# A change to a kernel

A Trainium2 kernel in raw Bass. Each change is traced through the code before it is run; then its result is given, and at the end why.

## The inputs

From the reference program:

~~~python
D_MODEL = 1024
BATCH = 1
SEQ = 256
DEPTH = 2
N_HEADS_MLA = 8
MLA_QK_NOPE = 64
MLA_QK_ROPE = 32
MLA_V = 64
MLA_Q_RANK = 768
MLA_KV_RANK = 256
MLA_QK = MLA_QK_NOPE + MLA_QK_ROPE
N_HEADS_SB = 8
SB_HEAD = 64
N_HEADS_MOBA = 8
MOBA_HEAD = 64
MOBA_BLOCK = 256
MOBA_TOPK = 3
MOBA_Q_CHUNK = 32
Q_BLOCK = 128
ROPE_THETA = 500000.0
PARTIAL_ROPE_DIM = MOBA_HEAD // 4
D_FF = 4 * D_MODEL
N_BRANCH = 3
EPS = 1e-6
NEG_INF = -1e30
W_MLA = N_HEADS_MLA * MLA_V
W_SB = N_HEADS_SB * SB_HEAD
W_MOBA = N_HEADS_MOBA * MOBA_HEAD
IN_SPLITS = (MLA_Q_RANK, MLA_KV_RANK, MLA_QK_ROPE, 3 * W_SB, 3 * W_MOBA, N_BRANCH * D_MODEL)
D_IN = sum(IN_SPLITS)
SPLIT_POINTS = [int(v) for v in np.cumsum(IN_SPLITS)[:-1]]
N_A_LAYERS = DEPTH // 2
N_B_LAYERS = DEPTH - N_A_LAYERS
N_DENSE = (DEPTH + 1) // 2
N_MOE = DEPTH // 2
ROPE_THETA_2 = 10000.0
LN_EPS = 1e-5
DN_ALPHA = (2.0 * DEPTH) ** 0.25
DN_BETA = (8.0 * DEPTH) ** -0.25
RET_HEADS = 4
RET_DK = D_MODEL // RET_HEADS
NSA_HEADS = 16
def setup_inputs(seed=0):
    out = dict(first_inputs(seed))
    for name, value in second_inputs(seed + 1).items():
        if name != "x":
            out[name + "_2"] = value
    return out
def setup_inputs(seed=0):
    import zlib
    import numpy as np
    out = dict(_drawn_inputs(seed))
    spreads = {}
    factors = {'norm1_g': 3.93,
     'q_norm_g': 8.0,
     'kv_norm_g': 8.0,
     'ret_gn_g_2': 17.796,
     'cmp_k_pe_2': 8.0,
     'cmp_k_w1_2': 2.858,
     'cmp_v_pe_2': 3.748}
    for name, (base, spread) in spreads.items():
        noise = np.random.default_rng([zlib.crc32(name.encode()), seed]).standard_normal(out[name].shape)
        drawn = base * np.exp(spread * noise) if base else spread * noise
        out[name] = __import__('jax').numpy.asarray(drawn.astype(out[name].dtype))
    for name, factor in factors.items():
        out[name] = (out[name] * factor).astype(out[name].dtype)
    return out
~~~

## The kernel

This version passes the check below. Parts that the changes do not touch are left out, as marked.

~~~python
from contextlib import ExitStack
import numpy as np
import concourse.bass as bass
from concourse import mybir
F32 = mybir.dt.float32
F32R = mybir.dt.float32r
BF16 = mybir.dt.bfloat16
I32 = mybir.dt.int32
ALU = mybir.AluOpType
ACT = mybir.ActivationFunctionType
AX = mybir.AxisListType.X
P = 128
S = 256
NT = S // P
D = 1024
DEPTH = 2
RING = 4
# ... lines 18 to 21 left out
USIZE = UROWS * UCOLS
# ... lines 23 to 39 left out
RELU2, SWIGLU, EXPERT = (512, 4, 1, 2), (256, 4, 2, 2), (512, 8, 1, 1)
CAP = 128
IDLE = (14, 4, 8)
ATT_UNITS, FF_UNITS = 88, 64
# ... lines 44 to 46 left out
def modulation_schedule():
    chunks, after, own = [(0, "b", i * 512, i * 512) for i in range(4)], [-2] * FIRST_MODS, [True] * FIRST_MODS
    for l in range(DEPTH):
        base = l * (ATT_UNITS + FF_UNITS)
# ... lines 51 to 58 left out
        after += [base + ATT_UNITS + 8 * n + 6 + 2 * i for n in range(len(rest)) for i in range(4)]
        own += [False] * (4 * len(rest))
    return chunks, after, own
MOD_CHUNKS, MOD_AFTER, MOD_OWN = modulation_schedule()
RAW_MODS = [m for m, own in enumerate(MOD_OWN) if not own]
OWN_MODS = [m for m, own in enumerate(MOD_OWN) if own and m >= FIRST_MODS]
# ... lines 65 to 70 stand in the diff
def mods_after(unit):
    return [m for m, after in enumerate(MOD_AFTER) if after == unit]
HEAD_GROUPS = [(0, 0, NH), (1, 0, NH // 2), (1, NH // 2, NH // 2)]
NSA_UNITS = [(name, int(i)) for name, i in (u.split(".") for u in (
    "kv0.0 kv0.1 kv0.2 kv0.3 q0.0 q0.1 q0.2 q0.3 q1.0 q1.1 v.0 q1.2 v.1 q1.3 v.2 kv1.0 v.3 kv1.1 k.0 kv1.2 k.1 kv1.3 k.2 "
    "gates.0 k.3 kv2.0 kv2.1 kv2.2 kv2.3").split())]
# ... lines 77 to 119 left out
class Counts:
    def __init__(self):
        self.n, self.loops = {}, []
        self.weave, self.pending = {}, None
    def at(self, name, more=0):
        v = self.n.get(name, 0) + more
        for reg, stride in self.loops:
            if stride.get(name):
                v = reg * stride[name] + v
        return v
    def add(self, name, k=1):
        self.n[name] = self.n.get(name, 0) + k
    def slot(self, ahead=0):
        k = self.n.get("unit", 0) + ahead
        v = k // RING
        for reg, stride in self.loops:
            assert stride.get("unit", 0) % RING == 0
            if stride.get("unit"):
                v = reg * (stride["unit"] // RING) + v
        return k % RING, v
    def raw_slot(self, ahead=0, size=RING, first=0):
        d = self.n.get("unit", 0) + ahead
        k = d + mods_through(d - 1) - first
# ... lines 143 to 145 left out
        for reg, stride in self.loops:
            assert stride.get("unit", 0) % size == 0
            if stride.get("unit"):
                v = reg * (stride["unit"] // size) + v
        return k % size, v
    def expert_slot(self, ahead=0):
        return self.raw_slot(ahead, EXPERT_RING, FIRST_EXPERT_RAW)
    def passed(self):
        unit = self.n["unit"] - 1
        pieces = self.weave.pop(unit, []) if not self.loops else []
        if self.pending is not None:
            pieces, self.pending = [self.pending] + pieces, None
        return pieces
    def parity(self, name):
        assert all(s.get(name, 0) % 2 == 0 for _, s in self.loops)
        return self.n.get(name, 0) % 2
class Silent:
    def _nothing(self, *a, **k):
        return self
    wait_ge = sem_inc = then_inc = drain = matmul = transpose = activation = dma_start = _nothing
# ... lines 166 to 168 left out
def loop(e, c, n, body):
    before, loops = dict(c.n), c.loops
    c.loops = []
    body(SILENT, 0)
    stride = {k: v - before.get(k, 0) for k, v in c.n.items() if v != before.get(k, 0)}
    c.n, c.loops = dict(before), loops
    if e is not SILENT:
        with e.Fori(0, n) as i:
            c.loops.append((i, stride))
            body(e, i)
            c.loops.pop()
    c.n = dict(before)
    if isinstance(n, int):
        for k, v in stride.items():
            c.add(k, n * v)
def program(nc, a, consts, decays, out):
    ctx = ExitStack()
    with ctx:
        def sb(name, shape, dt=F32):
            return ctx.enter_context(nc.sbuf_tensor(name, shape, dt))
        def sem(name):
            return ctx.enter_context(nc.semaphore(name))
        raw = sb("raw", [P, RING, USIZE])
        whi = sb("whi", [P, RING, USIZE], F32R)
        wlo = sb("wlo", [P, RING, USIZE], F32R)
# ... lines 194 to 223 left out
        gathered = [[sb(f"gathered_{part}{b}", [P, KB, P], F32R) for part in ("hi", "lo")] for b in range(2)]
        hidden_e = [sb(f"hidden_{part}", [P, 4, P], F32R) for part in ("hi", "lo")]
# ... lines 226 to 228 left out
        eh, el = (sb(f"out_{part}", [P, D], F32R)[:, :] for part in ("hi", "lo"))
        router_h, router_l = (sb(f"router_{part}", [P, KB, N_EXP], F32R)[:, :, :] for part in ("hi", "lo"))
        def k_(name):
            return const[:, CONST_AT[name][0]:CONST_AT[name][1]]
        ident = k_("ident")
        raw_ready = [sem(f"raw_ready{i}") for i in range(RING)]
# ... lines 235 to 240 stand in the diff
        evac_dve = sem("evac_dve")
        t_ready = sem("t_ready")
        t_hi = sem("t_hi")
        t_lo = sem("t_lo")
# ... lines 245 to 275 left out
        expert_raw = ([raw[:, (FIRST_EXPERT_RAW + i) % RING, :] for i in range(RING)] + [mod_b[:, i * USIZE:(i + 1) * USIZE] for i in range(3)]
# ... lines 277 to 337 left out
        cmp_a = route[:, 128:256].rearrange("p (t e f) -> p t e f", t=NT, e=N_EXP)
        cmp_b = route[:, 256:384].rearrange("p (t e f) -> p t e f", t=NT, e=N_EXP)
        rt = route[:, 384:512]
        def bank_order(n):
# ... lines 342 to 347 stand in the diff
                e.wait_ge(job_act, c.at("job_a", 1))
                e.wait_ge(job_dve, c.at("job_d", 1))
            def chunks_read(e):
                e.wait_ge(evac_act, c.at("chunk", 2))
# ... lines 352 to 355 left out
            def unit(e, lhs, tiles, k0, banks, width, first, last, blocks=UROWS, at=0):
                slot, _ = c.slot()
                e.wait_ge(split_hi, c.at("unit", 1))
                for t in range(tiles):
                    for j in range(blocks):
                        w = slice(j * USIZE // blocks, j * USIZE // blocks + width)
# ... lines 362 to 368 stand in the diff
                        mm = e.matmul(ps[0:lhs[2], banks[t], at:at + width], lhs[0][:, k0 + j, t * P:t * P + lhs[2]],
                                      wlo[:, slot, w], start=False, stop=last and j == blocks - 1)
                mm.then_inc(unit_used, 1)
                c.add("unit")
                for piece in c.passed():
                    piece(e)
            def half_unit(e, lhs, t, ahead, k0, bank, width, first, last, blocks=UROWS, at=0):
                slot, _ = c.slot(ahead)
                e.wait_ge(split_hi, c.at("unit", ahead + 1))
                for j in range(blocks):
                    w = slice(j * USIZE // blocks, j * USIZE // blocks + width)
# ... lines 380 to 386 stand in the diff
                                  start=False, stop=last and j == blocks - 1)
                return mm
            def by_tile(e, lhs, group, between={}, tell=False):
                for t in range(NT):
                    for i, (k0, banks, width, first, last, blocks, at) in enumerate(group):
                        for piece in between.get((t, i), ()):
                            piece(e)
                        mm = half_unit(e, lhs, t, i if t == 0 else 0, k0, banks[t], width, first, last, blocks, at)
# ... lines 395 to 416 left out
            def first_chunk(e, src, lhs, width=UCOLS):
# ... lines 418 to 421 left out
                by_tile(e, lhs, [(i * UROWS, (2 * side, 2 * side + 1), width, i == 0, i == 3, UROWS, 0) for i in range(4)],
# ... lines 423 to 431 left out
            def chunk(e, lhs, tiles, rows, width=UCOLS, k0=0):
# ... lines 433 to 435 left out
                for i in range(units_of(rows)):
                    unit(e, lhs, tiles, k0 + i * UROWS, (2 * side, 2 * side + 1), width, i == 0,
# ... lines 438 to 465 left out
            def sum_modulation(e):
                n = c.n.get("mod", 0)
# ... lines 468 to 628 left out
            def cmp_scores(e, t):
                for pair in range(NH):
                    at = (t * NH + pair) * 2 * N_CMP
                    mm = e.matmul(ps[:, 4, at:at + 2 * N_CMP], qT[:, pair, t * P:(t + 1) * P],
                                  kc[:, pair // 2].rearrange("p o n -> p (o n)"), start=True, stop=True)
# ... lines 634 to 663 left out
            def own_query_turns(first):
                def piece(e):
                    source(e)
                    for pair in range(first, first + 4, 2):
                        def fill(e, bank):
                            for j in range(2):
                                for t in range(NT):
                                    at = 1536 + (pair + j) * P
# ... lines 672 to 696 left out
            def step_in(e, lhs, kind, part, pieces={}):
                wide, _, _, tiles = kind
                if kind is SWIGLU:
                    for i in range(2):
                        unit(e, lhs, tiles, 4 * i, (0, 1), wide, i == 0, i == 1, 4, part * wide)
                elif kind is EXPERT:
                    for i in range(4):
                        unit(e, lhs, tiles, i * UROWS, (part,), UCOLS, i == 0, i == 3)
                        for piece in pieces.get(part * 4 + i, ()):
                            piece(e)
                else:
                    for i in (2 * part, 2 * part + 1):
# ... lines 709 to 715 left out
            def turn_hidden(e, kind):
                e.wait_ge(evac_dve, c.at("chunk", 2))
                if kind is RELU2:
# ... lines 719 to 741 left out
            def mlp(e, src, lhs, hid, width, kind):
                wide, _, pair, tiles = kind
                steps = width // wide
# ... lines 745 to 747 left out
                if kind is SWIGLU:
                    group = [(4 * i, (4, 5), wide, i == 0, i == 1, 4, part * wide) for part in range(2) for i in range(2)]
                else:
                    group = [(i * UROWS, (4, 5), UCOLS, i == 0, i == 3, UROWS, 0) for i in range(4)]
                by_tile(e, lhs, group, from_turns(src, 1 if kind is SWIGLU else 2))
                c.add("chunk")
                step(e, lhs, hid, kind, first=True)
                if kind is RELU2:
                    for _ in range(steps - 2):
                        step(e, lhs, hid, kind)
                else:
                    def body(e, i):
                        for _ in range(pair):
                            step(e, lhs, hid, kind)
                    for _ in range((steps - 2) % pair):
                        step(e, lhs, hid, kind)
                    loop(e, c, (steps - 2) // pair, body)
# ... lines 765 to 767 left out
            def layer(e, l):
                base = c.n.get("unit", 0)
                lat, X, Y = proj[:, :, 0:1056], (xh, xl, P), (yh, yl, P)
                def at(w, *pieces):
                    c.weave.setdefault(base + SIDE + w, []).extend(pieces)
# ... lines 773 to 823 left out
                for n in range(6 if l + 1 < DEPTH else 2):
                    at(ATT_UNITS - SIDE + 8 * n + 16, sum_modulation)
# ... lines 826 to 857 left out
                mlp(e, lambda t, b: work[:, t, b * P:(b + 1) * P], X, Y, D_FF, RELU2)
                c.add("chunk")
            def retention(e):
                X, Y = (xh, xl, P), (yh, yl, P)
                values = c.n.get("unit", 0) + 16
                gated, projected = values + 16, values + 32
                def at(i, *pieces):
                    c.weave.setdefault(i, []).extend(pieces)
# ... lines 866 to 936 left out
                def at(i, *pieces):
                    c.weave.setdefault(base + i, []).extend(pieces)
# ... lines 939 to 1013 left out
            def experts(e):
# ... lines 1015 to 1064 left out
                def scatter(b):
                    def part(t, n):
# ... lines 1067 to 1078 left out
                def one_expert(e, b, last=False):
                    now_, next_ = (tuple(gathered[b]) + (P,), tuple(gathered[1 - b]) + (P,))
                    hid = tuple(hidden_e) + (P,)
                    before = {4 + i: [piece] for i, piece in enumerate(scatter(1 - b))}
# ... lines 1083 to 1086 left out
                    else:
# ... lines 1088 to 1091 left out
                        e.sem_inc(pe_tick, 1)
# ... lines 1093 to 1099 left out
                def one_round(e, r):
# ... lines 1101 to 1113 left out
                    loop(e, c, N_EXP // 2 - 1, two)
# ... lines 1115 to 1118 left out
                loop(e, c, n_rounds, one_round)
# ... lines 1120 to 1141 left out
            pe.sem_inc(pe_tick, 1)
# ... lines 1143 to 1149 left out
        def act_program(act, c):
            def split(e, ahead):
                slot, _ = c.slot(ahead)
                at, turn_ = c.raw_slot(ahead)
                src, ready = raw[:, at, :], raw_ready[at]
                if c.expert_slot(ahead):
                    at, turn_ = c.expert_slot(ahead)
                    src, ready = expert_raw[at], expert_ready[at]
                e.wait_ge(ready, turn_ * 16 + 16)
                e.wait_ge(unit_used, c.at("unit", ahead + 1))
                e.activation(whi[:, slot, :], src, ACT.Copy).then_inc(split_hi, 1)
            def pass_units(e, n, pieces={}, first=0):
                for i in range(n):
                    split(e, LEAD)
# ... lines 1164 to 1166 left out
                    for piece in pieces.get(first + i, ()):
                        piece(e)
            def chunk(e, rows, read=None, pieces={}):
# ... lines 1170 to 1172 left out
                if read is None:
                    e.wait_ge(evac_dve, c.at("chunk", 2))
                    e.sem_inc(evac_act, 1)
                    return
                e.wait_ge(unit_used, c.at("unit", RING))
                read(e, 2 * side).then_inc(evac_act, 1)
            def side_chunk(e, rows, read=None, pieces={}):
# ... lines 1180 to 1182 left out
                through = c.at("unit", RING)
                def evacuate(e):
                    if read is None:
# ... lines 1186 to 1349 left out
            def activate(e, kind, bank=0):
                wide, tiles = kind[0], kind[3]
                e.wait_ge(unit_used, c.at("unit", RING))
                for t in range(tiles):
                    r = e.activation(act_tmp[:, t, 0:wide], ps[:, bank + t, 0:wide], ACT.Relu if kind is RELU2 else ACT.Silu)
# ... lines 1355 to 1363 left out
            def mlp(e, hi, width, kind, end):
                steps, pair = width // kind[0], kind[2]
# ... lines 1366 to 1368 left out
                if kind is RELU2:
                    for _ in range(steps - 1):
                        step(e, hi, kind)
                else:
                    def body(e, i):
                        for _ in range(pair):
                            step(e, hi, kind)
                    loop(e, c, (steps - 1) // pair, body)
                    for _ in range((steps - 1) % pair):
# ... lines 1378 to 1380 left out
            def layer(e, l):
                base = c.n.get("unit", 0)
                def at(w, *pieces):
                    c.weave.setdefault(base + SIDE + w, []).extend(pieces)
                def lat_squares(first, width, at_):
                    def piece(e):
                        if at_ == 0:
                            vec(e)
                        for t in range(NT):
                            e.drain()
                            e.activation(att[:, 5120:5120 + width], proj[:, t, first:first + width], ACT.Square,
                                         accum_out=st[:, at_ + t:at_ + t + 1])
                        e.drain()
                        r = e.activation(st[:, 8 + at_:10 + at_], st[:, at_:at_ + 2], ACT.Sqrt, bias=k_("eps"), scale=1.0 / width)
# ... lines 1395 to 1458 left out
                mlp(e, yh, D_FF, RELU2, norm_from_mlp)
            def retention(e):
                values = c.n.get("unit", 0) + 16
                gated, projected = values + 16, values + 32
                def at(i, *pieces):
                    c.weave.setdefault(i, []).extend(pieces)
# ... lines 1465 to 1489 left out
            def sparse_attention(e):
                base = c.n.get("unit", 0)
                def at(i, *pieces):
                    c.weave.setdefault(base + i, []).extend(pieces)
# ... lines 1494 to 1505 left out
                def gelu(w):
                    def piece(e):
                        e.wait_ge(unit_used, c.at("unit", RING - 1))
# ... lines 1509 to 1531 left out
                for name, i in NSA_UNITS:
# ... lines 1533 to 1537 left out
                    at_, through = NSA_COLUMNS[name], c.at("unit", RING)
                    def evacuate(e, side=side, at_=at_, through=through):
                        e.wait_ge(unit_used, through)
                        read = sigmoids if at_ is None else copy_to(proj[:, 0, at_:at_ + 512])
# ... lines 1542 to 1555 left out
            def experts(e):
# ... lines 1557 to 1565 left out
                n_rounds = 1 if e is SILENT else e.value_load(rounds[0:1, 0:1], min_val=1, max_val=2)
                def output(e):
                    e.wait_ge(unit_used, c.at("unit", RING))
                    for n in range(2):
                        e.activation(eh[:, n * 512:(n + 1) * 512], ps[:, 2 + n, :], ACT.Copy).then_inc(out_hi, 1)
                def one_expert(e, b, last=False):
# ... lines 1572 to 1574 left out
                    loop(e, c, D_FFE // 512 - 3, lambda e, s: step(e, hidden_e[0], EXPERT))
# ... lines 1576 to 1580 left out
                def one_round(e, r):
# ... lines 1582 to 1589 left out
                    loop(e, c, N_EXP // 2 - 1, two)
# ... lines 1591 to 1593 left out
                loop(e, c, n_rounds, one_round)
# ... lines 1595 to 1603 left out
            for u in range(LEAD - 1):
                split(act, u)
            turn(act, xh, KB, by_tile=(0,))
            split(act, LEAD - 1)
# ... lines 1608 to 1620 left out
        def gather_jobs(plain, b):
            out_ = []
            for half in range(2):
                for part in range(2):
                    out_.append(plain(gathered[b][part][:, half * 4:half * 4 + 4, :],
# ... lines 1626 to 1645 left out
                    + [plain(work[:, t, s * 512:(s + 1) * 512], lambda bank: ps[:, bank, :])
                       for s in range(2) for t in range(NT)])
        vec_ready_last, last_root = sem("vec_ready_last"), sem("last_root")
        def dve_program(dve, c):
# ... lines 1650 to 1658 stand in the diff
            def add_modulation(e, m):
                n, total = m // 4, mod_sum[:, m // 4 % 2, :]
                if MOD_OWN[m]:
                    w = ada_raw[:, :].rearrange("p (j n) -> p j n", j=UROWS)
                    e.wait_ge(ada_ready, OWN_MODS.index(m) * 16 + 16)
                else:
                    r = RAW_OF_MOD[m]
                    w = raw[:, r % RING, :].rearrange("p (j n) -> p j n", j=UROWS)
                    e.wait_ge(raw_ready[r % RING], r // RING * 16 + 16)
# ... lines 1668 to 1677 left out
            def take_modulation(e):
                n = c.n.get("mod", 0)
# ... lines 1680 to 1685 left out
            def pass_units(e, n, pieces={}, first=0):
                for i in range(n):
                    split(e, LEAD)
# ... lines 1689 to 1691 left out
                    for piece in pieces.get(first + i, ()):
                        piece(e)
            def chunk(e, rows, read=None, pieces=()):
# ... lines 1695 to 1697 left out
                if read is None:
                    e.wait_ge(evac_act, c.at("chunk", 2))
                    e.sem_inc(evac_dve, 1)
                    return
                e.wait_ge(unit_used, c.at("unit", RING))
                read(e, 2 * side).then_inc(evac_dve, 1)
            def side_chunk(e, rows, read=None, pieces={}):
# ... lines 1705 to 1707 left out
                through = c.at("unit", RING)
                def evacuate(e):
                    if read is None:
# ... lines 1711 to 1717 left out
            def turn(e, hi, lo, blocks, tiles=NT, by_tile=()):
                if by_tile:
                    for t, b in ((t, b) for t in by_tile for b in range(0, blocks, 4)):
# ... lines 1721 to 1724 left out
                        e.tensor_tensor(lo[w], ps[:, bank, :].rearrange("p (b s) -> p b s", b=4),
                                        hi[w].bitcast(F32), ALU.subtract).then_inc(t_lo, 1)
                    return
                for b in range(0, blocks, 2):
# ... lines 1729 to 1731 left out
                    e.tensor_tensor(lo[:, b:b + 2, :].rearrange("p b s -> p (b s)"), ps[:, bank, 0:2 * tiles * P],
                                    hi[:, b:b + 2, :].rearrange("p b s -> p (b s)").bitcast(F32),
                                    ALU.subtract).then_inc(t_lo, 1)
# ... lines 1735 to 1782 left out
            def rope(e, x1, x2, cos, sin, t1, t2):
# ... lines 1784 to 1789 left out
                e.tensor_tensor(x1, x1, t2, ALU.subtract)
# ... lines 1791 to 1862 left out
            def make_hidden(e, kind, bank=0):
                wide, tiles = kind[0], kind[3]
                e.wait_ge(evac_act, c.at("chunk", 2))
                for t in range(tiles):
                    other = act_tmp[:, t, :] if kind is RELU2 else ps[:, 1, :]
                    if kind is SWIGLU:
# ... lines 1869 to 1879 left out
            def mlp(e, hid, width, kind, end):
                steps, pair = width // kind[0], kind[2]
# ... lines 1882 to 1884 left out
                if kind is RELU2:
                    for _ in range(steps - 1):
                        step(e, hid, kind)
                else:
                    def body(e, i):
                        for _ in range(pair):
                            step(e, hid, kind)
                    loop(e, c, (steps - 1) // pair, body)
                    for _ in range((steps - 1) % pair):
# ... lines 1894 to 1896 left out
            def layer(e, l):
                base = c.n.get("unit", 0)
                def at(w, *pieces):
                    c.weave.setdefault(base + SIDE + w, []).extend(pieces)
                def lat_written(e):
                    chunks_read_by_act(e)
                    e.sem_inc(vec_ready, 1)
# ... lines 1904 to 1937 left out
                def queries_used(e):
                    e.sem_inc(bias_used[0], 1)
                def merged(e):
                    to_pe(e)
                def gates_used(e):
                    to_pe(e)
                    e.sem_inc(bias_used[2], 1)
                def values_used(e):
                    e.sem_inc(bias_used[3], 1)
# ... lines 1947 to 1998 left out
                for n in range(6 if l + 1 < DEPTH else 2):
                    at(ATT_UNITS - SIDE + 8 * n + 17, take_modulation)
                if l + 1 < DEPTH:
                    at(ATT_UNITS - SIDE + 8 * 5 + 18, lambda e: scale_gain(e, mod_b))
# ... lines 2003 to 2028 left out
                def norm_by_tile(e, columns, scaled, normed):
                    pass_units(e, 1)
                    for n in range(2):
                        tile_done(e)
                        columns(0, n)
                        if scaled is not None:
# ... lines 2035 to 2037 left out
                    e.wait_ge(unit_used, c.at("unit", RING))
                    columns(1, 0)
                    turn_first(e)
                    e.wait_ge(unit_used, c.at("unit", RING + 2))
                    columns(1, 1)
                    pass_units(e, 1)
                    if scaled is not None:
# ... lines 2045 to 2048 left out
                def projected(t, n):
# ... lines 2050 to 2054 left out
                    if t:
                        e.sem_inc(evac_dve, 1)
                    if t and n:
                        e.sem_inc(bias_used[1], 1)
# ... lines 2059 to 2065 left out
                def from_mlp(e):
                    def columns(t, n):
# ... lines 2068 to 2071 left out
                        if t and n:
                            e.sem_inc(evac_dve, 1)
# ... lines 2074 to 2086 left out
                    if l + 1 == DEPTH:
                        e.sem_inc(gain_a_used, 1)
                    c.add("chunk")
                mlp(e, (yh, yl), D_FF, RELU2, from_mlp)
# ... lines 2091 to 2097 left out
            def last_layer_norm(e):
# ... lines 2099 to 2108 left out
                for t in range(NT):
                    e.scalar_tensor_tensor(x[:, t, :], x[:, t, :], st[:, 64 + 2 * t:65 + 2 * t], gain_a[:, :],
                                           ALU.subtract, ALU.mult)
# ... lines 2112 to 2121 left out
            def add_columns(e, t, n, src):
# ... lines 2123 to 2125 left out
                if t and n:
                    e.sem_inc(evac_dve, 1)
# ... lines 2128 to 2134 left out
            def normed_tile(e, t):
                e.scalar_tensor_tensor(x[:, t, :], x[:, t, :], st[:, 64 + 2 * t:65 + 2 * t], gain_a[:, :],
                                       ALU.subtract, ALU.mult)
# ... lines 2138 to 2140 left out
            def layer_norm_ahead_of_experts(e, units, src):
# ... lines 2142 to 2148 left out
                e.wait_ge(unit_used, c.at("unit", RING + units - 1))
# ... lines 2150 to 2154 left out
                e.sem_inc(gain_a_used, 1)
                e.sem_inc(gain_b_used, 1)
            def layer_norm_by_tile(e, units, src, done=()):
# ... lines 2158 to 2166 left out
                if 0 not in done:
                    e.wait_ge(unit_used, c.at("unit", RING + units // 2 - 1))
# ... lines 2169 to 2171 left out
                e.wait_ge(unit_used, c.at("unit", RING + units - 2))
# ... lines 2173 to 2180 left out
                e.sem_inc(gain_a_used, 1)
                e.sem_inc(gain_b_used, 1)
            def mlp_sum(t, n):
                return ps[:, 2 + 2 * n + t, :]
            def retention(e):
# ... lines 2186 to 2195 left out
                values = c.n.get("unit", 0) + 16
                gated, projected = values + 16, values + 32
                def at(i, *pieces):
                    c.weave.setdefault(i, []).extend(pieces)
# ... lines 2200 to 2214 left out
                def moments(t, h):
                    def piece(e):
# ... lines 2217 to 2221 left out
                        e.scalar_tensor_tensor(view(t, h), view(t, h), st[:, 64 + 2 * i:65 + 2 * i],
                                               gn_g[:, h * 512:(h + 1) * 512], ALU.subtract, ALU.mult)
# ... lines 2224 to 2283 left out
            def sparse_attention(e):
                base = c.n.get("unit", 0)
                def at(i, *pieces):
                    c.weave.setdefault(base + i, []).extend(pieces)
# ... lines 2288 to 2326 left out
                def remainder(w):
                    def piece(e):
                        from_act(e)
                        e.tensor_tensor(flat_l[w], flat[w], flat_h[w].bitcast(F32), ALU.subtract)
# ... lines 2331 to 2364 left out
                def router_remainder(e):
                    from_act(e)
                    e.tensor_tensor(router_l, router, router_h.bitcast(F32), ALU.subtract)
                at(21, router_remainder)
                for name, i in NSA_UNITS:
# ... lines 2370 to 2374 left out
                    at_, through = NSA_COLUMNS[name], c.at("unit", RING)
                    def evacuate(e, side=side, at_=at_, through=through):
                        if at_ is None:
# ... lines 2378 to 2393 left out
            def cmp_scores(e):
# ... lines 2395 to 2404 left out
                e.tensor_tensor(whole, whole, over_heads(fac[:, 0:32], 32, N_CMP), ALU.subtract)
# ... lines 2406 to 2471 left out
            def experts(e):
# ... lines 2473 to 2476 left out
                e.tensor_tensor(xtl, x[:, :, :], xth.bitcast(F32), ALU.subtract)
# ... lines 2478 to 2499 left out
                for t in range(NT):
                    e.tensor_scalar(rt[:, t * 8:(t + 1) * 8], logit[:, t, :], rt[:, 32 + t:33 + t], None, ALU.subtract)
# ... lines 2502 to 2524 left out
                e.sem_inc(rounds_ready, 1)
                n_rounds = 1 if e is SILENT else e.value_load(rounds[0:1, 0:1], min_val=1, max_val=2)
# ... lines 2527 to 2536 left out
                def output(e):
                    for n in range(2):
# ... lines 2539 to 2541 left out
                        e.tensor_tensor(el[:, w], ps[:, 2 + n, :], eh[:, w].bitcast(F32), ALU.subtract).then_inc(out_lo, 1)
                def add_output(b):
                    def part(t, n):
# ... lines 2545 to 2551 left out
                    return [part(t, n) for n in range(2) for t in range(NT)]
                def one_expert(e, i, b, last=False):
# ... lines 2554 to 2560 left out
                    loop(e, c, D_FFE // 512 - 3, lambda e, s: step(e, hidden_e, EXPERT))
# ... lines 2562 to 2566 left out
                def one_round(e, r):
# ... lines 2568 to 2577 left out
                    loop(e, c, N_EXP // 2 - 1, two)
# ... lines 2579 to 2586 left out
                loop(e, c, n_rounds, one_round)
# ... lines 2588 to 2610 left out
            for part in (p1, p2, p3):
                dve.scalar_tensor_tensor(flat_angle[0], flat_turns[0], -part, flat_angle[0], ALU.mult, ALU.add)
# ... lines 2613 to 2677 left out
            split(dve, 0)
            turn_first(dve)
            for u in range(1, LEAD):
                split(dve, u)
# ... lines 2682 to 2690 left out
        def sp_program(sp, c):
            def load(e, src):
                slot, _ = c.raw_slot()
                if c.loops:
                    e.wait_ge(split_lo, c.at("unit", 1))
                else:
                    buffer_free(e, c.n.get("unit", 0) + mods_through(c.n.get("unit", 0) - 1))
                dst = raw[:, slot, :]
                if len(src.shape) == 3:
                    dst = dst.rearrange("p (j n) -> p j n", j=src.shape[1])[:, :, 0:src.shape[2]]
                e.dma_start(dst, src).then_inc(raw_ready[slot], 16)
                c.add("unit")
                if not c.loops and e is not SILENT:
# ... lines 2704 to 2708 left out
                        if MOD_OWN[m]:
                            load_own_modulation(e, m)
            def buffer_free(e, r):
                before = r - RING
# ... lines 2713 to 2719 stand in the diff
            def load_own_modulation(e, m):
                i = OWN_MODS.index(m)
                if i:
                    e.wait_ge(mod_used, OWN_MODS[i - 1] + 1)
                e.dma_start(ada_raw[:, :], ada_rows(m)).then_inc(ada_ready, 16)
            def load_modulation(e, m):
                r = RAW_OF_MOD[m]
                buffer_free(e, r)
                e.dma_start(raw[:, r % RING, :], ada_rows(m)).then_inc(raw_ready[r % RING], 16)
            def load_expert(e, src, first=False):
                at, _ = c.expert_slot()
                e.wait_ge(split_lo, c.at("unit", 1 if first else 1 + RING - EXPERT_RING))
# ... lines 2732 to 2737 left out
            def columns(e, w, n_rows, first, width):
                for i in range(units_of(n_rows)):
                    load(e, rows(w, i * UROWS * P)[:, :, bass.ds(first, width)])
            def tiled(e, w, n_rows, column):
                for i in range(units_of(n_rows)):
                    load(e, tile(w, column, i, units_of(n_rows)))
            def mlp_in(e, w_in, steps, kind, s, units=range(8), first=False):
                for u in units:
                    if kind is SWIGLU and u < 4:
                        load(e, tile(w_in, s + u // 2 * steps, u % 2, 2))
                    elif kind is EXPERT:
                        load_expert(e, tile(w_in, s + u // 4 * steps, u % 4), first)
                    elif u < 4:
                        load(e, tile(w_in, s, u % 4))
            def mlp_out(e, w_out, steps, kind, s, by_columns=False):
                groups = kind[0] // 256
                order = [(kg, n) for kg in range(groups) for n in range(2)]
                for kg, n in sorted(order, key=lambda o: o[::-1]) if by_columns else order:
# ... lines 2756 to 2771 stand in the diff
            def layer(e, l):
                w_in = a["w_in"][l]
                for half in range(2):
                    if half:
                        mlp(e, a["w_ff1"][l], a["w_ff2"][l], D_FF, RELU2)
# ... lines 2777 to 2779 left out
                    for i in range(3):
                        tiled(e, w_in, D, i)
                    columns(e, a["w_uq"][l], Q_RANK, 0, 512)
                    columns(e, a["w_uq"][l], Q_RANK, 512, 256)
                    tiled(e, a["w_ukv"][l], KV_RANK, 0)
                    tiled(e, a["w_ukv"][l], KV_RANK, 1)
                    for i in range(3):
                        tiled(e, w_in, D, 3 + i)
                    for branch, w_o in ((1, "w_o_sb"), (0, "w_o_mla"), (2, "w_o_moba")):
                        for n in range(2):
                            tiled(e, w_in, D, 6 + 2 * branch + n)
                        for n in range(2):
                            tiled(e, a[w_o][l], 512, n)
                    for half in range(2):
                        for n in range(2):
                            for k in range(2):
                                load(e, tile(a["w_out"][l], n, 2 * half + k))
            def experts(e):
                w_in, w_out = a["moe_w_in_2"][0], a["moe_w_out_2"][0]
                assert c.n["unit"] == FIRST_EXPERT_UNIT, c.n["unit"]
                mlp_in(e, w_in[0], D_FFE // 512, EXPERT, 0, range(LEAD), first=True)
                e.wait_ge(rounds_ready, 1)
                n_rounds = e.value_load(rounds[0:1, 0:1], min_val=1, max_val=2)
                def one_expert(e, i):
                    def body(e, s):
                        mlp_in(e, w_in[i], D_FFE // 512, EXPERT, s + 1)
                        mlp_out(e, w_out[i], D_FFE // 512, EXPERT, s)
                    loop(e, c, D_FFE // 512 - 1, body)
                    mlp_in(e, w_in[i + 1], D_FFE // 512, EXPERT, 0)
                    mlp_out(e, w_out[i], D_FFE // 512, EXPERT, D_FFE // 512 - 1)
                def one_round(e, r):
                    mlp_in(e, w_in[0], D_FFE // 512, EXPERT, 0, range(LEAD, 8))
                    loop(e, c, N_EXP - 1, one_expert)
                    def body(e, s):
                        mlp_in(e, w_in[N_EXP - 1], D_FFE // 512, EXPERT, s + 1)
                        mlp_out(e, w_out[N_EXP - 1], D_FFE // 512, EXPERT, s)
                    loop(e, c, D_FFE // 512 - 1, body)
                    mlp_out(e, w_out[N_EXP - 1], D_FFE // 512, EXPERT, D_FFE // 512 - 1)
                    mlp_in(e, w_in[0], D_FFE // 512, EXPERT, 0, range(LEAD))
                loop(e, c, n_rounds, one_round)
            sp.dma_start(const[:, 0:NFIRST], consts[:, 0:NFIRST]).then_inc(const_ready, 16)
            sp.dma_start(st[:, 16:24], a["c"].rearrange("o (k p) -> p (o k)", p=P),
                         allow_slow_non_contiguous=True).then_inc(c_ready, 16)
            sp.dma_start(posi[:, :], a["positions"].rearrange("o (t p) -> p (o t)", p=P),
                         allow_slow_non_contiguous=True).then_inc(positions_ready, 16)
            for i, m in enumerate(FIRST_LOADS):
                sp.dma_start(first_raw[m], ada_rows(m)).then_inc(first_ready[m], 16)
                if i == 7:
                    sp.dma_start(x[:, :, :], a["x"].rearrange("o (t p) n -> p (o t) n", p=P)).then_inc(x_ready, 16)
# ... lines 2829 to 2837 stand in the diff
            for name, i in NSA_UNITS:
                if name == "gates":
                    load(sp, rows(a["nsa_w_gates"], 0, KB))
                elif name in ("v", "k"):
                    load(sp, tile(a[f"cmp_{name}_w1_2"], 0, i))
                elif name[:2] == "kv":
                    load(sp, tile(a["nsa_w_kv_2"], NSA_COLUMNS[name] // 512, i))
                else:
                    load(sp, tile(a["nsa_w_q_2"][0], NSA_COLUMNS[name] // 512 - 3, i))
            for n in range(2):
                tiled(sp, a["nsa_w_out_2"][0], D, n)
            experts(sp)
            rows_out = out.rearrange("o (t p) n -> p (o t) n", p=P)
            sp.wait_ge(x_done, 1)
            sp.dma_start(rows_out[:, 0, :], x[:, 0, :]).then_inc(stored, 16)
            for h in range(2):
                sp.wait_ge(x_done, 2 + h)
                sp.dma_start(rows_out[:, 1, h * 512:(h + 1) * 512], x[:, 1, h * 512:(h + 1) * 512]).then_inc(stored, 16)
            sp.wait_ge(stored, 48)
        def pool_program(pool, c):
            def broadcast(v, n):
                return v.rearrange("(o n) -> o n", o=1).broadcast_to([P, n])
            def after(e, used, name):
                c.add(name)
                e.wait_ge(used, c.at(name))
                e.sem_inc(pool_tick, 1)
            pool.memset(zero[:, :], 0.0).then_inc(zero_ready, 1)
            for s, n in ((split_lo, RING), (unit_used, RING), (evac_act, 2), (evac_dve, 2), (t_lo, 2), (job_act, 1),
                         (job_dve, 1), (comb_free, 2), (gain_a_used, 1), (gain_b_used, 1), (bias_used[1], 1), (bias_used[2], 1),
                         (mod_used, FIRST_MODS)):
                pool.sem_inc(s, n)
            def load_bias(e, l, region):
                buf, at, to = ((mod_a[:, 0:2 * D], 3 * D, 5 * D), (mod_a[:, 2 * D:3 * D], 2 * D, 3 * D),
# ... lines 2871 to 2876 stand in the diff
                e.dma_start(gain_b[:, 0:768], broadcast(a["q_norm_g"][l], 768)).then_inc(gain_b_ready, 16)
# ... lines 2878 to 2889 stand in the diff
            load_bias(pool, 0, 2)
            pool.wait_ge(first_used, 2)
            after(pool, gain_a_used, "ga")
            pool.dma_start(gain_a[:, :], broadcast(a["norm1_g"][0], D)).then_inc(gain_a_ready, 16)
            pool.wait_ge(first_used, 7)
            pool.dma_start(const[:, NFIRST:], consts[:, NFIRST:]).then_inc(tables_ready, 16)
            for l in range(DEPTH):
# ... lines 2897 to 2902 stand in the diff
                    pool.dma_start(mod_a[:, 0:1024], decays).then_inc(extra_ready, 16)
                    pool.dma_start(mod_a[:, 1024:3072], broadcast(a["ret_gn_g_2"][0], 2048)).then_inc(extra_ready, 16)
                ready = gain_a_ready if i < 3 else last_gain
                pool.dma_start(gain_a[:, :], broadcast(a["ln_g_2"][i // 2][i % 2], D)).then_inc(ready, 16)
# ... lines 2907 to 2912 stand in the diff
                    pool.dma_start(cmp_w2[:, 1], a["cmp_v_w2_2"].rearrange("(b p) n -> p b n", p=P)).then_inc(extra_small, 16)
                    for w, pe in enumerate(("cmp_k_pe_2", "cmp_v_pe_2")):
                        pool.dma_start(pe_col[:, w, :], a[pe].rearrange("(b r) d -> (r d) b", r=2),
                                       allow_slow_non_contiguous=True).then_inc(extra_small, 16)
# ... lines 2917 to 2923 left out
        def _(sp):
            sp_program(sp, Counts())
# ... lines 2926 to 2934 left out
NAMES = ["x", "c", "positions", "w_ada", "b_ada", "norm1_g", "norm2_g", "w_in", "q_norm_g", "w_uq", "kv_norm_g",
         "w_ukv", "w_o_mla", "w_o_sb", "w_o_moba", "w_out", "w_ff1", "w_ff2", "final_norm_g", "ret_w_in_2",
# ... lines 2937 to 2939 left out
TILED = ["w_ada", "w_ukv", "w_o_mla", "w_o_sb", "w_o_moba", "w_out", "w_ff1", "w_ff2", "ret_w_in_2", "ret_w_out_2",
# ... lines 2941 to 2949 left out
def kernel(**inputs):
# ... lines 2951 to 2957 left out
    laid["w_in"], laid["w_in_narrow"] = in_tiles(laid["w_in"][:, :, IN_SB:]), laid["w_in"][:, :, :IN_SB]
# ... lines 2959 to 2969 left out
~~~

## The check

Each version is built for the chip and then run in the instruction-level simulator with its race detector on. The run must end, and the outputs must be finite and agree with the reference within bounds. A version can fail by a data race, a semaphore race, a deadlock, NaN or inf, wrong values, a read of memory that it has not written, or a refusal by the build. The simulator fills memory that was never written with NaN and refuses most reads of bytes that still belong to an earlier tile.

## Change 1, to the kernel above

~~~diff
--- before.py
+++ after.py
@@ -65,6 +65,7 @@
 RAW_OF_MOD = {m: MOD_AFTER[m] + 1 + i for i, m in enumerate(RAW_MODS)}
 MOD_OF_RAW = {r: m for m, r in RAW_OF_MOD.items()}
 FIRST_EXPERT_UNIT = 471
+POOL_UNITS = [s + i for s in (88, 152, 240, 304, 368) for i in range(4)] + [435, 436, 437]
 FIRST_EXPERT_RAW = FIRST_EXPERT_UNIT + len(RAW_MODS)
 def mods_through(unit):
     return sum(MOD_AFTER[m] <= unit for m in RAW_MODS)
@@ -235,6 +236,7 @@
         expert_ready = [sem(f"expert_ready{i}") for i in range(EXPERT_RING)]
         split_hi = sem("split_hi")
         split_lo = sem("split_lo")
+        pool_lo = sem("pool_lo")
         unit_used = sem("unit_used")
         tile_used = sem("tile_used")
         evac_act = sem("evac_act")
@@ -342,6 +344,12 @@
             return [h for odd in range(2) for h in range(odd, n, 2)]
         def units_of(k_rows):
             return k_rows // (UROWS * P)
+        def wait_remainder(e, c, ahead=0):
+            unit = c.n.get("unit", 0) + ahead
+            if unit in POOL_UNITS and not c.loops:
+                e.wait_ge(pool_lo, POOL_UNITS.index(unit) + 1)
+            else:
+                e.wait_ge(split_lo, c.at("unit", ahead + RING + 1))
         def pe_program(pe, c):
             def clear(e):
                 e.wait_ge(t_lo, c.at("t", 2))
@@ -362,7 +370,7 @@
                         for part in lhs[:2]:
                             e.matmul(ps[0:lhs[2], banks[t], at:at + width], part[:, k0 + j, t * P:t * P + lhs[2]],
                                      whi[:, slot, w], start=first and j == 0 and part is lhs[0], stop=False)
-                e.wait_ge(split_lo, c.at("unit", RING + 1))
+                wait_remainder(e, c)
                 for t in range(tiles):
                     for j in range(blocks):
                         w = slice(j * USIZE // blocks, j * USIZE // blocks + width)
@@ -380,7 +388,7 @@
                     for part in lhs[:2]:
                         e.matmul(ps[:, bank, at:at + width], part[:, k0 + j, t * P:(t + 1) * P], whi[:, slot, w],
                                  start=first and j == 0 and part is lhs[0], stop=False)
-                e.wait_ge(split_lo, c.at("unit", ahead + RING + 1))
+                wait_remainder(e, c, ahead)
                 for j in range(blocks):
                     w = slice(j * USIZE // blocks, j * USIZE // blocks + width)
                     mm = e.matmul(ps[:, bank, at:at + width], lhs[0][:, k0 + j, t * P:(t + 1) * P], wlo[:, slot, w],
@@ -1650,9 +1658,12 @@
             def split(e, ahead):
                 slot, _ = c.slot(ahead)
                 src = expert_raw[c.expert_slot(ahead)[0]] if c.expert_slot(ahead) else raw[:, c.raw_slot(ahead)[0], :]
-                e.wait_ge(split_hi, c.at("unit", ahead + 1))
-                e.tensor_tensor(wlo[:, slot, :], src, whi[:, slot, :].bitcast(F32),
-                                ALU.subtract).then_inc(split_lo, 1)
+                if not c.loops and c.n.get("unit", 0) + ahead in POOL_UNITS:
+                    e.sem_inc(split_lo, 1)
+                else:
+                    e.wait_ge(split_hi, c.at("unit", ahead + 1))
+                    e.tensor_tensor(wlo[:, slot, :], src, whi[:, slot, :].bitcast(F32),
+                                    ALU.subtract).then_inc(split_lo, 1)
                 if not c.loops and e is not SILENT:
                     for m in mods_after(c.n.get("unit", 0) + ahead):
                         add_modulation(e, m)
@@ -2713,7 +2724,11 @@
                 if before in MOD_OF_RAW:
                     e.wait_ge(mod_used, MOD_OF_RAW[before] + 1)
                 elif before >= 0:
-                    e.wait_ge(split_lo, before - sum(o < before for o in MOD_OF_RAW) + 1 + RING)
+                    unit = before - sum(o < before for o in MOD_OF_RAW)
+                    if unit in POOL_UNITS:
+                        e.wait_ge(pool_lo, POOL_UNITS.index(unit) + 1)
+                    else:
+                        e.wait_ge(split_lo, unit + 1 + RING)
             def ada_rows(m):
                 l, _, _, first = MOD_CHUNKS[m // 4]
                 return tile(a["w_ada"][l], first // 512, m % 4)
@@ -2756,16 +2771,9 @@
                     (load_expert if kind is EXPERT else load)(
                         e, tile(w_out, n, s * groups + kg, steps * groups))
             def mlp(e, w_in, w_out, width, kind):
-                steps, pair = width // kind[0], kind[2]
+                steps = width // kind[0]
                 mlp_in(e, w_in, steps, kind, 0)
-                def body(e, i):
-                    for k in range(pair):
-                        mlp_in(e, w_in, steps, kind, i * pair + (k + 1))
-                        mlp_out(e, w_out, steps, kind, i * pair + k)
-                looped = 0 if kind is RELU2 else (steps - 1) // pair
-                if looped:
-                    loop(e, c, looped, body)
-                for s in range(looped * pair, steps - 1):
+                for s in range(steps - 1):
                     mlp_in(e, w_in, steps, kind, s + 1)
                     mlp_out(e, w_out, steps, kind, s)
                 mlp_out(e, w_out, steps, kind, steps - 1, by_columns=True)
@@ -2829,9 +2837,8 @@
             sp.wait_ge(raw_cleared, 1)
             for l in range(DEPTH):
                 layer(sp, l)
-            for part in range(3):
-                loop(sp, c, 2, lambda e, i: [tiled(e, a["ret_w_in_2"][0], D, i * 2 + (part * 4 + side))
-                                             for side in range(2)])
+            for side in range(12):
+                tiled(sp, a["ret_w_in_2"][0], D, side)
             for kg, n in RET_OUT + [(kg, n) for n in range(2) for kg in (6, 7)]:
                 load(sp, tile(a["ret_w_out_2"][0], n, kg, 8))
             mlp(sp, a["ffn_w_in_2"][0], a["ffn_w_out_2"][0], D_FF2, SWIGLU)
@@ -2871,6 +2878,15 @@
                                (mod_b[:, 0:2 * D], 0, 2 * D), (mod_b[:, 2 * D:3 * D], 5 * D, 6 * D))[region]
                 after(e, bias_used[region], f"bias{region}")
                 e.dma_start(buf, broadcast(a["b_ada"][l][at:to], to - at)).then_inc(bias_ready[region], 16)
+            def split(e, unit):
+                at = (unit + mods_through(unit - 1)) % RING
+                e.wait_ge(split_hi, unit + 1)
+                e.tensor_tensor(wlo[:, unit % RING, :], raw[:, at, :], whi[:, unit % RING, :].bitcast(F32),
+                                ALU.subtract).then_inc(pool_lo, 1)
+            def seam(e, first):
+                for unit in POOL_UNITS:
+                    if first <= unit < first + 4:
+                        split(e, unit)
             def layer(e, l):
                 load_bias(e, l, 1)
                 after(e, gain_b_used, "gb")
@@ -2878,12 +2894,15 @@
                 e.dma_start(gain_b[:, 768:1024], broadcast(a["kv_norm_g"][l], 256)).then_inc(gain_b_ready, 16)
                 after(e, gain_a_used, "ga")
                 e.dma_start(gain_a[:, :], broadcast(a["norm2_g"][l], D)).then_inc(gain_a_ready, 16)
+                if l:
+                    seam(e, l * (ATT_UNITS + FF_UNITS))
                 load_bias(e, l, 3)
                 load_bias(e, l, 0)
                 if l + 1 < DEPTH:
                     after(e, gain_a_used, "ga")
                     e.dma_start(gain_a[:, :], broadcast(a["norm1_g"][l + 1], D)).then_inc(gain_a_ready, 16)
                     load_bias(e, l + 1, 2)
+                    seam(e, ATT_UNITS)
             narrow = raw[:, :, :].rearrange("p r (j n) -> p (r j) n", j=UROWS)[:, :, 352:512]
             pool.memset(narrow, 0.0).then_inc(raw_cleared, 1)
             pool.wait_ge(first_used, 1)
@@ -2897,6 +2916,8 @@
                 layer(pool, l)
             after(pool, gain_a_used, "ga")
             pool.dma_start(gain_a[:, :], broadcast(a["final_norm_g"], D)).then_inc(gain_a_ready, 16)
+            seam(pool, 240)
+            seam(pool, 304)
             for i in range(4):
                 after(pool, gain_a_used, "ga")
                 if i == 0:
@@ -2907,6 +2928,8 @@
                 after(pool, gain_b_used, "gb")
                 ready = gain_b_ready if i < 3 else last_gain
                 pool.dma_start(gain_b[:, :], broadcast(a["ln_b_2"][i // 2][i % 2], D)).then_inc(ready, 16)
+                if i < 2:
+                    seam(pool, (368, 434)[i])
                 if i == 0:
                     pool.wait_ge(extra_used, 1)
                     pool.dma_start(cmp_w2[:, 0], a["cmp_k_w2_2"].rearrange("(b p) n -> p b n", p=P)).then_inc(extra_small, 16)
~~~

### Trace

1. The hunks in order.
- `POOL_UNITS`: 88-91, 152-155, 240-243, 304-307, 368-371, 435-437 (23 units).
- New semaphore `pool_lo`.
- `wait_remainder`: PE waits on `pool_lo` for those units outside loops, else on `split_lo`. It is used in `unit` and `half_unit`.
- DVE `split`: for those units a bare `e.sem_inc(split_lo, 1)` replaces the wait on `split_hi` and the subtraction.
- SP `buffer_free`: waits on `pool_lo` for those units.
- SP `mlp` and the retention loads: loops unrolled.
- Pool: `split`, `seam`, and six seam calls that write `wlo`.

2. Unit numbers. A layer has 88 + 64 units, so 88 and 240 start the two MLPs, and 152 and 304 follow them. Retention loads 12 x 4 + 16 = 64, so the feed-forward starts at 368. The SWIGLU steps take 4 + 2 units. `FIRST_EXPERT_UNIT` 471 less 29 NSA units and 8 output units gives 434, so there are 66 units, or 11 steps. DVE loops over 10 of them as 5 x 2, 60 units. If 4 units pass before the loop, it passes 372..431 and splits `LEAD` ahead. `LEAD` is in left-out lines; 3 would put 434 inside the loop and 435 first outside it. That fits a list starting at 435, so DVE would not also subtract 435.

3. Does the silent pass in `loop` disturb this? It sets `c.loops = []`, so `split` could take the new branch for a listed unit, but only on `SILENT`, whose `sem_inc` and `wait_ge` do nothing. The counts are restored by `c.n = dict(before)`. Closed.

4. Pool slots and operands. Pool uses `(unit + mods_through(unit - 1)) % RING`, the visible formula of `raw_slot` with `first=0`. The `wlo` slot is `unit % RING`, as in `slot`. The operands are SBUF only, so Pool's lack of PSUM does not bite. Types and widths are those of the DVE instruction. Pool's splits read only `raw` and `whi` and write only `wlo`, so one does not read what its neighbour wrote.

5. Who orders Pool's `wlo` write? For unit 88, Pool waits `split_hi >= 89`. ACT's 89th increment follows its wait `unit_used >= 89`, which with 4 initial counts means 85 units used: unit 84, the former owner of slot 0, is done. The same ACT instruction waited for the raw DMA. PE then waits `pool_lo >= 1`. DVE's write for 92 needs `split_hi >= 93`, which needs unit 88 used. Closed by the `unit_used` wait in ACT's `split`.

6. Raw reuse. `buffer_free` waits `pool_lo >= index + 1` for a Pool unit before the slot is reloaded. A looped `load` would have waited on `split_lo`, which now moves before Pool has read. That would have been unsafe, and it is why the loops go. Retention order: `i*2 + part*4 + side` ran 0..11, equal to `range(12)`. Feed-forward steps 0..9, then the tail, match. Expert loads wait on units of about 462 and later, none of them in the list.

7. Can Pool's queue deadlock? `seam(88)` stands behind `after(gain_a_used)` for `norm1_g[1]`, which waits for norm2 of layer 0 to be used. PE's first tile at 88 waits for Pool meanwhile. In `norm_by_tile` the second tile's columns wait `RING` and then `RING + 2` past the counter, which reads as units 86 and 87. Neither needs unit 88, so DVE can reach the release. The line that raises `gain_a_used` there is left out.

8. Other seams. `seam(152)` follows norm2_g[1], released by the use of norm1[1]; `seam(240)` follows the final gain, released by norm2[1]. `seam(304)` needs only ACT's splits of 304..307, which need units through 303. `seam(368)` follows the first LN gains, and `seam(434)` follows gains released by the LN at 368. No printed cycle appears.

9. Does `split_lo` still tell which unit is ready? Before, each count came from a subtraction's own completion. Now 88..91 are counted by bare `sem_inc`. Unit 87 is ordinary: PE waits `split_lo >= 87 + 4 + 1 = 92`. With the subtraction of 86 complete the value is 91. DVE issues the subtraction of 87 (`.then_inc(split_lo, 1)`), then the `sem_inc` for 88. Either increment makes 92.

10. What orders those two increments? The new branch has no wait and no drain. The Trainium skill's PSUM page says semaphore operations run on the sequencer, which waits only for earlier engine instructions to be dispatched. An increment on such an instruction is no completion signal; a drain would be. So the increment of 88 may arrive while 87 is still subtracting, and PE may read `wlo` slot 3 while it is being written.

11. Does other work separate 87 from 88? 87 is split at counter 84 and 88 at 85, if `LEAD` is 3. `norm_by_tile` enters at 84, and its first line is `pass_units(e, 1)`, which splits 87 before any tile work. The split of 88 belongs to its second `pass_units(e, 1)`, behind tile 0's work, part of which is in left-out lines. A drain or a chain of waits there would close the question; none is printed. Inside `pass_units`, lines 1689-1691 are left out too.

12. Does PE's later work prove 87 complete? PE's only wait for the remainder of 87 is `split_lo >= 92`. Its `split_hi` wait covers ACT alone. SP's reload of the raw slot of 87 waits on the same 92, so a DMA could also overwrite the source.

13. Is this how the older bare increments were ordered? In `chunk` the increment of `evac_dve` stands after `e.wait_ge(evac_act, c.at("chunk", 2))`, a handshake with the other engine. `split_lo` has nothing of the kind. Other bare increments, such as the one in `add_columns`, have left-out neighbours and decide nothing.

14. The same boundary occurs at 151/152, 239/240, 303/304, 367/368 and 434/435. Inside a Pool run the ambiguity is harmless, because PE uses `pool_lo` there. Unit 92 needs its own subtraction to reach 97.

15. Weighing. Slots, loads, seams and data order hold in the printed lines. The fault is that `split_lo` mixes completion increments with unordered sequencer increments, so the wait for the last ordinary unit before each seam can be met by the wrong one. It is first met at 87/88. It is possible rather than certain, because a left-out drain, or a stricter order of bare increments on the engine, would remove it. A deadlock through a left-out `gain_a_used` ranks lower. The forecast is a semaphore race.

Verdict before the run: it fails with a semaphore race (chance of passing: 42 in 100).

### Result

The version failed with a semaphore race.

~~~text
SemaphoreRace: DVE (I-20683) increments semaphore 117:split_lo from 439 to 440 and is not ordered after SP (I-1249)'s wait for it >= 438, which can be met by DVE (I-20674) (incremented it to 438) and also by this update: on hardware the wait may pass after either.
~~~

## Trying a fix

Steps 9, 10 and 14 found it, at boundary 434/435. SP's `>= 438` is `buffer_free` for unit 433. The 439-to-440 update is the bare `sem_inc` for unit 435, behind the subtraction of 434. It can be made to follow the counted completions by an exact wait or an explicit drain in the shared DVE `split` branch; the exact wait is tried here.

~~~diff
--- before.py
+++ after.py
@@ -1660,4 +1660,5 @@
                 src = expert_raw[c.expert_slot(ahead)[0]] if c.expert_slot(ahead) else raw[:, c.raw_slot(ahead)[0], :]
                 if not c.loops and c.n.get("unit", 0) + ahead in POOL_UNITS:
+                    e.wait_ge(split_lo, c.at("unit", ahead + RING))
                     e.sem_inc(split_lo, 1)
                 else:
~~~

Before unit u is counted, `split_lo` ends at u + 4 with the initial four, so the DVE wait is 439 for unit 435 and covers every earlier subtraction. All those increments are already issued, so the wait cannot deadlock by itself. One edit covers all six boundaries. The remaining risk is a data race that the first message hid, since the bare branch still lacks the `split_hi` wait on which left-out pieces may have leaned. That risk is moderate. Chance of passing: 76 in 100.

The patched version passed the check.

The run confirms that the exact wait removes the reported race and that no further fault shows in the simulator; the patched version was not run on a chip. It cures the fault: the bare increment follows every earlier completion. DVE gives up only the freedom to issue that count, and what stands behind it, while earlier subtractions run. Why 434/435 was reported rather than 87/88 stays open.

## Why change 1 failed

The deciding rule is from the Trainium skill's PSUM page: the sequencer waits only for dispatch of earlier engine instructions, so its increment is no completion signal. With only unit 432 counted, the bare increment alone could meet SP's wait, and SP might reload a raw slot that DVE is still reading.

Before the change every count after the initial ones was `.then_inc(split_lo, 1)` on the subtraction itself. By that page a chip could be harmed too, depending on timing (not run).

The trace in hindsight. The forecast was right. Steps 9, 10 and 14 decided it.

Step 15 is too narrow in "the wait for the last ordinary unit before each seam": SP's wait belongs to unit 433, the last but one, since 434 is also ordinary; a wait of 439 for 434 could be met early in the same way. Its "first met at 87/88" is not borne out: the reported pair is at unit 435. Whether left-out lines order 87/88 stays open.

Steps 9 to 11 worked on PE's wait; the message names SP's, which step 12 touched. Steps 2 and 11 guessed `LEAD` as 3, and steps 7 and 11 rested on left-out lines. Step 7's "units 86 and 87" is miscounted: with no unit passed between them in the printed lines, waits of `RING` and `RING + 2` lie two units apart, so from step 11's entry at 84, with two units passed before the first wait, they mean units through 85 and through 87; that neither needs unit 88 still holds. The patched version's pass settles the deadlock doubt of steps 7 and 8 for the simulator.

To carry over. When an engine's work moves elsewhere but its semaphore count is kept by a bare increment, check every wait for the preceding units, not just the last, and whether the increment is ordered after the completions that the wait counts (by a drain, a completed instruction or an exact wait) or after that wait itself; either is enough.
